# A change to a kernel

A Trainium2 kernel in Tile. Each change is traced through the code before it is run; then its result is given, and at the end why.

## The inputs

From the reference program:

~~~python
D_MODEL = 1024
BATCH = 1
SEQ = 256
DEPTH = 2
GRID_W = 64
CTX_LEN = 256
EPS = 1e-6
N_HEADS = 8
HEAD_DIM = 64
V_DIM = 2 * HEAD_DIM
QK_W = N_HEADS * 2 * HEAD_DIM
ATTN_W = N_HEADS * V_DIM
ROPE_HALF = HEAD_DIM // 2
ROPE_BASE = 10000.0
Q_BLOCK = 128
POOL_SIZES = (2, 4, 8, 16)
N_POOL_GROUPS = 4
POOL_W = D_MODEL
POOL_G = POOL_W // N_POOL_GROUPS
CONV_W = D_MODEL
CONV_K = 3
N_BRANCH = 3
N_MOD = 6
N_KEYS = 128
N_EXPERTS = N_KEYS * N_KEYS
PEER_HEADS = 8
PEER_TOPK = 16
PEER_QDIM = 256
PEER_HALF = PEER_QDIM // 2
PEER_CHUNK = 128
Q_OFF = 0
K_OFF = Q_OFF + QK_W
V_OFF = K_OFF + QK_W
POOL_OFF = V_OFF + ATTN_W
CIN_OFF = POOL_OFF + POOL_W
CB_OFF = CIN_OFF + CONV_W
CC_OFF = CB_OFF + CONV_W
GATE_OFF = CC_OFF + CONV_W
IN_W = GATE_OFF + N_BRANCH * D_MODEL
RET_HEADS = (3 * D_MODEL // 8) // HEAD_DIM
MOBA_HEADS = (3 * D_MODEL // 8) // HEAD_DIM
CONV_GROUPS = (D_MODEL // 4) // HEAD_DIM
RET_WIDTH = RET_HEADS * HEAD_DIM
MOBA_WIDTH = MOBA_HEADS * HEAD_DIM
def setup_inputs(seed=0):
    out = dict(first_inputs(seed))
    for name, value in second_inputs(seed + 1).items():
        if name != "x":
            out[name + "_2"] = value
    return out
def setup_inputs(seed=0):
    import zlib
    import numpy as np
    out = dict(_drawn_inputs(seed))
    spreads = {}
    factors = {'q_norm_g': 4.801,
     'k_norm_g': 4.751,
     'attn_norm_g': 3.327,
     'pool_scale': 2.853,
     'ffn1_norm_2': 4.408,
     'mix_norm_2': 2.769,
     'conv_b_2': 3.161,
     'conv_ln_g_2': 34.615,
     'conv_ln_b_2': 31.696,
     'ffn2_norm_2': 5.445,
     'final_norm_2': 7.434}
    for name, (base, spread) in spreads.items():
        noise = np.random.default_rng([zlib.crc32(name.encode()), seed]).standard_normal(out[name].shape)
        drawn = base * np.exp(spread * noise) if base else spread * noise
        out[name] = __import__('jax').numpy.asarray(drawn.astype(out[name].dtype))
    for name, factor in factors.items():
        out[name] = (out[name] * factor).astype(out[name].dtype)
    return out
~~~

## The kernel

This version passes the check below. Parts that the changes do not touch are left out, as marked.

~~~python
import math
from contextlib import ExitStack
import numpy as np
import concourse.bass as bass
import concourse.tile as tile
from concourse import mybir
from concourse._compat import with_exitstack
F32 = mybir.dt.float32
F32R = mybir.dt.float32r
F16 = mybir.dt.float16
I32 = mybir.dt.int32
U32 = mybir.dt.uint32
# ... lines 13 to 16 left out
NL = 2
# ... lines 18 to 32 left out
XA, XB = 6,1
GATES = (4, 5, 6, 7, 0, 1, 2, 3)
EARLY = 6
P2 = 1500
def mod_slots(ct, b):
    return (16 + (ct - 1) * 2 + b - 1,) if ct and b else ()
def gate_slots(k, b):
    i = 2 * k + b
    return (30, 31) if i == 0 else (31 + i,) if i < 9 else ()
LATE = [i for i in range(16, 118) if i % 2 or i % 20 == 0]
def mod_late(i):
    n = LATE.index(i)
    return (0, 40 + n) if n < 8 else (1, n - 8)
START = ([("mod", 0, u) for u in (0, 1, 2, 3, 8, 9, 10, 11, 4, 5)] + [("conv", 0, 0)] + [("mod", 0, u) for u in (6, 7)]
         + [("conv", 0, 1)] + [("mod", 0, u) for u in (12, 13, 14, 15)] + [("conv", 0, 2)])
def ffn_down(n):
    return [] if n in (0, NFF - 1) else [n - 1] if n < NFF else [NFF - 2, NFF - 1]
def plan():
    order = []
    def qkv(l, p):
        for u in range(2):
            order.append(("v", l, p * 2 + u))
        for u in range(4):
            order.append(("qk", l, p * 4 + u))
    order.extend(START)
    for l in range(NL):
        for ct in range(8):
            for b in range(3):
                if l or ct:
                    order.append(("conv", l, ct * 3 + b))
                if l == 0:
                    order.extend(("modt", 0, n) for n in mod_slots(ct, b))
        for k, n in enumerate(GATES):
            for b, u in enumerate((("gate", l, 16 + n), ("co", l, n))):
# ... lines 67 to 86 stand in the diff
            order.append(("wq", l, u))
        for i in range(128):
            order.append(("u", l, i))
            if l == 0 and i in LATE:
                order.append(("modt",) + mod_late(i))
        for i in range(128):
            order.append(("vv", l, i))
    for l in range(NL):
        def ffn(w):
            for n in range(NFF + 1):
                if n < NFF:
                    order.append(("f%dg" % w, l, n))
                    order.append(("f%du" % w, l, n))
                for u in ffn_down(n):
                    order.append(("f%dd" % w, l, u))
        ffn(1)
        for u in range(7):
            order.append(("t2", l, u))
        for u in range(24):
            order.append(("n2", l, u))
        for u in O2_ORDER:
# ... lines 108 to 113 stand in the diff
    def __init__(self, nc, pool, order, arrays, raw_bufs=5, hl_bufs=3, ahead=2):
        self.nc, self.pool, self.order, self.arrays = nc, pool, order, arrays
        self.rb, self.hb, self.ahead = raw_bufs, hl_bufs, ahead
        self.side = None
        self.more, self.limit = (None, 0), 0
        self.own = {}
        self.p = self.nd = self.ns = self.nh = 0
        self.raw, self.hi, self.hl = {}, {}, {}
        self.pool_every = 0
        self.pre = {}
    def _ap(self, i):
        k, l, u = self.order[i]
        a = self.arrays[k]
        return a[l, u]
    def extend(self, pool, bufs, upto):
        self.more, self.limit = (pool, bufs), self.order.index(upto)
    def early(self, pool, units):
        for key in units:
            i = self.order.index(key)
            assert i >= self.nd
            self.pre[i] = pool
    def early_load(self, key):
        i = self.order.index(key)
        raw = self.pre[i].tile([128, 1024], F32, name="er", bufs=1)
        a = self._ap(i)
        self.nc.sync.dma_start(raw[:, :a.shape[1]], a)
        self.pre[i] = (self.pre[i], raw, a.shape[1])
    def early_split(self, key):
        pool, raw, w = self.pre[self.order.index(key)]
        h = pool.tile([128, 1024], F32R, name="eh", bufs=EARLY)
        self.nc.scalar.activation(h[:, :w], raw[:, :w], AF.Copy)
        lo = pool.tile([128, 1024], F32R, name="el", bufs=EARLY)
        self.nc.vector.tensor_sub(lo[:, :w], raw[:, :w], h[:, :w].bitcast(F32))
        self.pre[self.order.index(key)] = (h, lo)
# ... lines 148 to 150 left out
        live = [x[2] for x in self.raw.values()]
        pool, bufs = self.more
# ... lines 153 to 157 left out
        t = (pool if extra else self.pool).tile([128, 1024], F32, name="raw", bufs=bufs if extra else self.rb)
        self.nc.sync.dma_start(t[:, :w], a)
        self.raw[i] = (t, w, extra)
# ... lines 161 to 172 left out
    def _low(self, i):
# ... lines 174 to 176 left out
        on_pool = self.pool_every and i % self.pool_every == 0
# ... lines 178 to 182 left out
    def _split(self, i):
        return self.order[i][0] != "modt" and i not in self.pre
    def pump(self, ahead=None):
        n = len(self.order)
        ahead = self.ahead if ahead is None else ahead
        while self.ns < n and sum(k >= self.p for k in self.hl) < ahead:
            self._loads()
            while self.nh < min(n, self.nd) and sum(k >= self.p for k in self.hi) < 2:
# ... lines 191 to 193 left out
            if self._split(self.ns):
                self._low(self.ns)
            self.ns += 1
        self._loads()
    def _loads(self):
        while self.nd < len(self.order) and self._load(self.nd):
            self.nd += 1
    def next(self, kind, l, u, ahead=None):
        assert self.order[self.p] == (kind, l, u), (self.order[self.p], (kind, l, u))
# ... lines 203 to 213 left out
class Side:
# ... lines 215 to 218 left out
        self.slot = [0.0] * 4
# ... lines 220 to 281 left out
    def tick(self, dt):
        self.now += dt
        while True:
            while any(x[0] <= self.now for x in self.lates):
# ... lines 286 to 304 left out
    def drain(self):
        while self.lanes or self.lates:
            self.step()
@with_exitstack
def tile_dit_peer_conformer(ctx: ExitStack, tc: tile.TileContext, A, out):
    nc = tc.nc
    consts = ctx.enter_context(tc.tile_pool(name="consts", bufs=1))
    strm = ctx.enter_context(tc.tile_pool(name="strm", bufs=2))
    psum = ctx.enter_context(tc.tile_pool(name="psum", bufs=4, space=bass.MemoryType.PSUM))
# ... lines 314 to 316 left out
        return psum.tile([128, 512], F32, name="pA", bufs=4)
# ... lines 318 to 320 left out
        return psum.tile([128, 512], F32, name="pB", bufs=4)
    W = Stream(nc, strm, plan(), A)
# ... lines 323 to 373 left out
    def mod_unit(l, c, u, bank):
# ... lines 375 to 377 left out
        h, lo = W.next("mod", l, c * 4 + u)
# ... lines 379 to 394 left out
    def mod_tile(l, n, S, junk):
        raw = W.next("modt", l, n)
# ... lines 397 to 426 left out
    def two_rows(pool, upd, halves, tiles, ss, bufs=2):
# ... lines 428 to 439 left out
    def norm_rows(pool, tiles, ss, bufs=2, act=True):
# ... lines 441 to 452 left out
        xfs, held = {}, {}
# ... lines 454 to 509 left out
    def tproj(key, X, T, bank=None, mid=None):
        h, lo = W.next(*key)
# ... lines 512 to 524 left out
    def ktile_acc(acc, kind, l, units, stat_of, first, last):
        for k, u in enumerate(units):
            end = last and k == len(units) - 1
            w = W.next(kind, l, u)
# ... lines 529 to 536 left out
    def mixer(l, kp, norm_ctx=None, convs=None):
        last = l == NL - 1
        lam_init = 0.8 - 0.6 * math.exp(-0.3 * l)
        T = 256 if last else 512
        nt = T // 128
        ns = T // 256
        with ExitStack() as st:
# ... lines 544 to 550 left out
            ups = [mp.tile([128, ns, 272], F32, name=f"upad{i}") for i in range(2)]
# ... lines 552 to 572 left out
            if l == 0:
                W.extend(phase.enter_context(tc.tile_pool(name="raw1", bufs=1)), XB, ("gate", 0, 16 + GATES[0]))
# ... lines 575 to 585 left out
            for ct in range(8):
# ... lines 587 to 594 left out
                nc.vector.tensor_mul(u[:, :, 8:264], ph[:, :T].rearrange("p (s t) -> p s t", t=256),
                                     cs.rearrange("p (s t) -> p s t", t=256))
                pb = proj(2)
                y = m1.tile([128, ns, 256], F32, name="tmpb", bufs=2)
                nc.vector.tensor_scalar(y, u[:, :, 7:263], pc(l, "cw", ct), None, op0=OP.mult)
                for k in (1, 2):
                    nc.vector.scalar_tensor_tensor(y, u[:, :, 7 + k:263 + k], pc(l, "cw", k * 8 + ct), y,
                                                   op0=OP.mult, op1=OP.add)
                yf = y.rearrange("p s t -> p (s t)")
                nc.vector.scalar_tensor_tensor(yf, yf, 0.5, pb[:, :T], op0=OP.mult, op1=OP.mult)
                split(CG[0][:, ct], CG[1][:, ct], yf)
                if l == 1 and ct < 2:
                    norm_ctx[ct]()
                if l == 1 and ct == 2:
                    W.pool_every = 0
                if l == 0 and ct == 0:
                    nc.scalar.activation(S, S, AF.Silu)
                    nc.gpsimd.dma_start(sb_d, S[0:1].rearrange("p s k -> p (s k)"))
            tables()
            def sig(pool, key, tag="sig"):
                p = tproj(key, X, T)
                g = pool.tile([128, T], F32, name=tag, bufs=2 if tag == "sig" else 4)
                nc.scalar.activation(g, p[:, :T], AF.Tanh, scale=0.5)
                use("a", T)
                return g
            for k, n in enumerate(GATES):
                g = sig(m1, ("gate", l, 16 + n))
                md(gate_slots(k, 0))
                pco = tproj(("co", l, n), CG, T)
                md(gate_slots(k, 1))
                nc.vector.scalar_tensor_tensor(merged[:, n], g, 1.0, pco[:, :T], op0=OP.add, op1=OP.mult)
# ... lines 626 to 632 stand in the diff
                def post_a(t):
                    busy.add(t)
                    n0 = 256 if (last and t >= 2) else 0
                    g0 = n0 // 64
                    ng = 8 - g0
                    q = qk[t]
                    s2 = m2.tile([128, 512], F32, name="qsq", bufs=1)
                    nc.scalar.activation(s2[:, n0:], q[:, n0:], AF.Square)
                    yield "a", 512
                    s8 = tiny.tile([128, 8], F32, name="s8", bufs=4)
                    nc.vector.tensor_reduce(s8[:, g0:], s2[:, n0:].rearrange("p (g d) -> p g d", d=64), axis=AX.X, op=OP.add)
                    nc.vector.tensor_scalar(s8[:, g0:], s8[:, g0:], 1.0 / 64, EPS, op0=OP.mult, op1=OP.add)
# ... lines 645 to 651 stand in the diff
                    q = qk[t]
                    q3 = q[:, n0:].rearrange("p (g d) -> p g d", d=64)
                    nc.vector.tensor_mul(q3, q3, R.pop(("p", t))[:, :, None].to_broadcast([128, ng, 64]))
                    k0 = n0 // 256
                    q4 = q[:, n0:].rearrange("p (q g d) -> p q g d", d=64, g=4)
                    if t < 2:
                        s2 = m2.tile([128, 512], F32, name="qsq", bufs=1)
                        b2 = s2.rearrange("p (q g d) -> p q g d", d=64, g=4)
                        for hf in range(2):
                            nc.vector.tensor_mul(b2[:, :, :, hf * 32:hf * 32 + 32], q4[:, :, :, 32 - hf * 32:64 - hf * 32],
# ... lines 662 to 671 stand in the diff
                    QT[hh] = [m2.tile([128, T], F32R, name="qt" + x, bufs=2) for x in "HL"]
                    KT[hh] = [m2.tile([128, 512], F32R, name="kt" + x, bufs=2) for x in "HL"]
                    bs = []
                    for c, n in ((cq, nt), (ck, 4)):
                        b = bankB()
                        for t in range(n):
                            nc.tensor.transpose(b[:, t * 128:(t + 1) * 128], qk[t][:, c], ident)
                        bs.append(b[:, :n * 128])
                    pre_done.add((p, hh))
                    yield "e", 0
                    for dst, b in zip((QT[hh], KT[hh]), bs):
                        yield from split2(*dst, b, 512)
                def scores(hh, s, qts):
                    k0 = 256 * s
                    nk = 512 - k0
                    nq = len(qts)
                    bs = [bankB() for _ in range(2)]
                    for n, qt in enumerate(qts):
                        q0 = s * 256 + qt * 128
                        for a_, b_, st, en in ((0, 0, True, False), (0, 1, False, False), (1, 0, False, True)):
                            for i in range(2):
                                r = slice(i * 64, i * 64 + 64)
                                nc.tensor.matmul(bs[i][:, n * nk:(n + 1) * nk], QT[hh][a_][r, q0:q0 + 128],
                                                 KT[hh][b_][r, k0:512], start=st, stop=en)
                    yield "e", 0
                    sm = tiny.tile([128, 4, 2, 2], F32, name="sm", bufs=4)
                    e = m2.tile([128, 2, 2, 256], F32, name="e", bufs=3)
                    ev = e.rearrange("p i a b -> p i (a b)")
# ... lines 700 to 706 stand in the diff
                            nc.scalar.activation(ev[:, i, c], bs[i][:, c], AF.Exp, bias=sm[:, 1, i, n:n + 1],
                                                 scale=0.125, accum_out=sm[:, 2, i, n:n + 1])
                    yield "a", 1400 * nq * nk // 512
                    nc.vector.reciprocal(sm[:, 3, :, :nq], sm[:, 2, :, :nq])
                    nc.vector.tensor_scalar(sm[:, 3, 1, :nq], sm[:, 3, 1, :nq], nlam, None, op0=OP.mult)
                    for n, qt in enumerate(qts):
                        c = slice(n * nk, (n + 1) * nk)
                        nc.vector.tensor_scalar(ev[:, 0, c], ev[:, 0, c], sm[:, 3, 0, n:n + 1], None, op0=OP.mult)
                        nc.vector.scalar_tensor_tensor(ev[:, 0, c], ev[:, 1, c], sm[:, 3, 1, n:n + 1], ev[:, 0, c],
                                                       op0=OP.mult, op1=OP.add)
                        E[hh, s, qt] = ev[:, 0, c]
                    yield "v", 1200 * nq * nk // 512 + 200
                def trans(hh, s):
                    nkt = 4 - 2 * s
                    AT[hh, s] = [m2.tile([128, nkt, 256], F32R, name=f"at{s}{x}") for x in "HL"]
                    bs = []
                    for k2 in range(nkt // 2):
                        b = bankB()
                        for j in range(2):
                            for qt in range(2):
                                kk = (k2 * 2 + j) * 128
                                nc.tensor.transpose(b[:, j * 256 + qt * 128:j * 256 + qt * 128 + 128],
                                                    E[hh, s, qt][:, kk:kk + 128], ident)
                        bs.append(b.rearrange("p (j q) -> p j q", j=2))
                    yield "e", 0
                    for k2, br in enumerate(bs):
                        yield from split2(*[x[:, k2 * 2:k2 * 2 + 2] for x in AT[hh, s]], br, 512)
                def outp(hh, s):
                    nkt = 4 - 2 * s
                    if hh not in OT:
                        OT[hh] = m2.tile([128, T], F32, name="ot", bufs=4)
                        SQ[hh] = m2.tile([128, T], F32, name="sq", bufs=1)
                    po = bankB()
                    for kt in range(nkt):
                        vt = s * 2 + kt
                        e0 = hh * 128
                        mm3(po[:, :256], (vh[:, vt, e0:e0 + 128], vl[:, vt, e0:e0 + 128]),
                            (AT[hh, s][0][:, kt], AT[hh, s][1][:, kt]), kt == 0, kt == nkt - 1)
                    c = slice(s * 256, s * 256 + 256)
                    yield "e", 0
                    nc.scalar.activation(SQ[hh][:, c], po[:, :256], AF.Square)
                    nc.scalar.activation(OT[hh][:, c], po[:, :256], AF.Copy)
                    yield "a", 600
                def sums(hh):
                    pr = bankB()
                    for t in range(nt):
                        nc.tensor.matmul(pr[:, t:t + 1], SQ[hh][:, t * 128:(t + 1) * 128], ones, start=True, stop=True)
                    yield "e", 0
                    r = R[hh] = tiny.tile([128, nt], F32, name=f"rs{nt}")
# ... lines 756 to 762 stand in the diff
                        nc.tensor.transpose(pb[:, t * 128:(t + 1) * 128], R[hh][:, t:t + 1].to_broadcast([128, 128]), ident)
                    an = OT[hh]
                    yield "e", 0
                    nc.vector.scalar_tensor_tensor(an, OT[hh], ang, pb[:, :T], op0=OP.mult, op1=OP.mult)
                    yield "v", T
                    attns[2 * p + hh] = an
                if not last:
                    steps = [(post_a, 0), (post_a, 1), (post_b, 0), (post_a, 2), (post_b, 1), (post_a, 3), (post_b, 2), (post_b, 3), (pre, 0), (scores, 0, 0, (0,)), (scores, 0, 1, (0, 1)), (scores, 0, 0, (1,)), (pre, 1), (trans, 0, 1),
                             (scores, 1, 0, (0,)), (trans, 0, 0), (outp, 0, 1), (scores, 1, 1, (0, 1)), (outp, 0, 0),
                             (scores, 1, 0, (1,)), (sums, 0), (trans, 1, 1), (cast, 0), (trans, 1, 0), (outp, 1, 1),
                             (outp, 1, 0), (sums, 1), (cast, 1)]
                else:
                    steps = [(post_a, 0), (post_a, 1), (post_b, 0), (post_a, 2), (post_b, 1), (post_a, 3), (post_b, 2), (post_b, 3), (pre, 0), (scores, 0, 0, (0,)), (pre, 1), (scores, 0, 0, (1,)), (scores, 1, 0, (0,)), (trans, 0, 0),
                             (scores, 1, 0, (1,)), (outp, 0, 0), (trans, 1, 0), (sums, 0), (outp, 1, 0), (cast, 0),
                             (sums, 1), (cast, 1)]
                at = {}
                def seen(k):
                    return lambda: k in emitted
                def after(*keys):
                    return lambda: max(at.get(k, INF) for k in keys)
                for f, *a in steps:
                    hh = a[0]
                    if f is post_a:
                        d = (0.0, lambda: not busy, 0, 0.0, 0.8, 0.0)
                    elif f is post_b:
                        d = (after((post_a, hh)), lambda: not busy, 0, 0.0, 0.8, 0.0)
                    elif f is pre:
                        d = (after(*((post_b, t) for t in range(4))), seen((p - 1, "s", hh)), 2, 0.0, 1.3, 213.0 * (nt + 4))
                    elif f is scores:
                        s_, nq = a[1], len(a[2])
                        d = (after((pre, hh)), lambda: live[0] < 3 and (p - 1, "s", 1) in emitted, 2, 0.0, 1.3,
                             6 * nq * (512 - 256 * s_) / 2.4)
# ... lines 795 to 800 left out
                    elif f is sums:
                        d = (after(*((outp, hh, z) for z in range(ns))), None, 1, 0.0, 0.6, 107.0 * nt)
                    else:
                        d = (after((sums, hh)), None, 1, 0.0, 1.0, 213.0 * nt)
# ... lines 805 to 821 left out
            emitted = {(-1, "s", 0), (-1, "s", 1), (-1, "o", 1), (-1, "c")}
            merged_ = set()
            live = [0]
            attns, pre_done = {}, set()
            def qkv(p):
                nv = 3 if last else 2
                while p >= nv and (p - nv, "o", 1) not in emitted:
                    side.step()
                vh = m2.tile([128, 4, 256], F32R, name="vh", bufs=nv)
                vl = m2.tile([128, 4, 256], F32R, name="vl", bufs=nv)
                bv = [bankA() for _ in range(2)]
                wv = [W.next("v", l, p * 2 + u, 1) for u in range(2)]
                for t in range(4):
                    c = slice(t * 128, t * 128 + 128)
                    for d in range(8):
                        j = (d % 4) * 256
                        mm3(bv[t // 2][:, t % 2 * 256:t % 2 * 256 + 256], (X[0][:, d, c], X[1][:, d, c]),
                            [x[:, j:j + 256] for x in wv[d // 4]], d == 0, d == 7)
                        tick(3 * 256 / 2.4)
                for i in range(2):
                    split(vh[:, 2 * i:2 * i + 2], vl[:, 2 * i:2 * i + 2], bv[i].rearrange("p (t e) -> p t e", t=2))
                    use("a", 512)
                    use("v", 512)
                bk = [bankA() for _ in range(4)]
                for u in range(4):
                    h, lo = W.next("qk", l, p * 4 + u)
                    for t in range(4):
                        n0 = 256 if (last and t >= 2) else 0
                        for j in range(2):
                            d = u * 2 + j
                            c = slice(t * 128, t * 128 + 128)
                            w0 = j * 512
# ... lines 854 to 860 stand in the diff
                    n0 = 256 if (last and t >= 2) else 0
                    q = m2.tile([128, 512], F32, name=f"qk{t}", bufs=2) if last else hres[t // 2][:, (t % 2) * 512:(t % 2) * 512 + 512]
                    if t % 2:
                        nc.vector.tensor_copy(q[:, n0:], bk[t][:, n0:])
                    else:
                        nc.scalar.activation(q[:, n0:], bk[t][:, n0:], AF.Copy)
                    use("v" if t % 2 else "a", 512 - n0)
                    qk.append(q)
                return qk, vh, vl
            def finish(g):
                while side.active(g):
                    side.step()
            def gates(n, tag="sig"):
                return [sig(m2, ("gate", l, n + j), tag) for j in range(2)]
            def merge(p, gs=None):
                gs = gs or gates(2 * p)
                finish(gens[p])
                for j in range(2):
                    n = 2 * p + j
                    g = gs[j]
                    nc.vector.scalar_tensor_tensor(g, g, 1.0, attns.pop(n), op0=OP.add, op1=OP.mult)
                    nc.gpsimd.tensor_add(merged[:, n], merged[:, n], g)
                    use("v", T)
                    use("p", T)
                merged_.add(p)
            def chain(n, PL):
                lo_w = (2, 4, 8, 16)[n] // 2
                hi_w = lo_w - 1
                for j in range(2):
                    u = ups[j]
                    yield (0.0, lambda: (n, j) in pooled, 0, 0.0, 0.0, 0.0)
                    c_, a0, a1 = u, 0, 272
                    for lev in range(n + 1):
                        nx = m2.tile([128, ns, 272], F32, name=f"ps{lev % 2}")
                        b0, b1 = (1, 0) if lev == 0 else (1 << (lev - 1), 1 << (lev - 1))
                        nc.gpsimd.tensor_add(nx[:, :, a0 + b0:a1 - b1], c_[:, :, a0:a1 - b0 - b1], c_[:, :, a0 + b0 + b1:a1])
                        a0, a1 = a0 + b0, a1 - b1
                        c_ = nx
                    m = m2.tile([128, ns, 272], F32, name=f"ps{(n + 1) % 2}")[:, :, 0:256]
                    yield (side.use("p", (n + 1) * 280 * ns), None, 0, 0.0, 0.0, 0.0)
                    nc.vector.scalar_tensor_tensor(m, c_[:, :, 8:264], 1.0 / (2 * lo_w), u[:, :, 8:264], op0=OP.mult, op1=OP.subtract)
                    for e0, ew, ic in ((0, lo_w, 0), (256 - hi_w, hi_w, 8)):
                        if ew == 0:
                            continue
                        ed = icnt[:, n * 16 + ic:n * 16 + ic + ew]
                        nc.gpsimd.tensor_mul(m[:, :, e0:e0 + ew], c_[:, :, 8 + e0:8 + e0 + ew], ed[:, None, :].to_broadcast([128, ns, ew]))
                        nc.gpsimd.tensor_sub(m[:, :, e0:e0 + ew], m[:, :, e0:e0 + ew], u[:, :, 8 + e0:8 + e0 + ew])
                    side.use("v", 256 * ns)
                    yield (side.use("p", 200), None, 0, 0.0, 0.0, 0.0)
                    plh, pll = [z[:, j].rearrange("p (s t) -> p s t", t=256) for z in PL]
                    nc.scalar.activation(plh, m, AF.Copy)
                    yield (side.use("a", T), None, 0, 0.0, 0.0, 0.0)
                    nc.vector.tensor_sub(pll, m, plh.bitcast(F32))
                    side.use("v", T)
            pooled = set()
            gens = []
            def start(p):
# ... lines 918 to 924 stand in the diff
                    use("a", T)
                    use("v", T)
            for n in range(4):
                PL = [m2.tile([128, 2, T], F32R, name="plH"), m2.tile([128, 2, T], F32R, name="plL")]
                for j in range(2):
                    ct = 2 * n + j
                    pp = tproj(("pool", l, ct), X, T)
                    u = ups[j]
                    nc.scalar.activation(u[:, :, 8:264], pp[:, :T].rearrange("p (s t) -> p s t", t=256), AF.Copy)
                    use("a", T)
                    pooled.add((n, j))
# ... lines 936 to 946 stand in the diff
                for g in gs:
                    nc.vector.tensor_scalar(g, g, 0.5, 0.5, op0=OP.mult, op1=OP.add)
                    use("v", T)
                finish(ch)
                h, lo = W.next("pw", l, n)
                for j in range(2):
                    pp = bankA()
                    for c in range(2):
                        o = c * 256 + j * 128
                        mm3(pp[:, :T], (h[:, o:o + 128], lo[:, o:o + 128]), (PL[0][:, c], PL[1][:, c]), c == 0, c == 1)
                    tick(6 * T / 2.4)
                    tm = gs[j]
                    nc.vector.scalar_tensor_tensor(tm, pp[:, :T], pc(l, "psc", 2 * n + j), gs[j], op0=OP.mult, op1=OP.mult)
# ... lines 960 to 967 stand in the diff
                    d = u * 2 + j
                    ts = slice(t * 128, t * 128 + 128)
                    mm3(bk[t], (X[0][:, d, ts], X[1][:, d, ts]),
                        [x[:, j * 512:(j + 1) * 512] for x in w], d == 0, d == 7)
                    tick(3 * 512 / 2.4)
            bks = []
            for c in range(2 if last else 1):
                bks.append([bankA() for _ in range(nt)])
                for u in range(3):
                    w = W.next("wo", l, c * 4 + u)
                    for t in range(nt):
                        wo_mm(t, u, w, c, bks[c])
            merge(3, g3)
            side.drain()
            cur["side"] = W.side = None
            W.pool_every = 0
            phase.close()
            keys = kp.enter_context(tc.tile_pool(name=f"keys{l}", bufs=1, side="right")).tile([128, 16, 128], F32, name="keys")
            m3 = phase.enter_context(tc.tile_pool(name=f"mixc{l}", bufs=1))
            hs = list(hres)
            if not last:
                W.own[W.order.index(("wq", l, 0))] = (m3, 1)
                for i in range(2):
                    nc.sync.dma_start(hres[i], A["x"][i * 128:(i + 1) * 128, :])
                for i in range(2):
                    t = m3.tile([128, D], F32, name=f"hcw{i}")
                    nc.scalar.dma_start(t, A["ctx"][i * 128:(i + 1) * 128, :])
                    hs.append(t)
            for n in (6, 7):
                split(X[0][:, n, :T], X[1][:, n, :T], merged[:, n])
            rows = [gate_row(m3, l, 2, s) for s in range(ns)]
            for i in range(0, 16, 4):
                nc.scalar.dma_start(keys[:, i:i + 4].rearrange("p a b -> p (a b)"), A["keys"][l][:, i * 128:(i + 4) * 128])
            ss = [new_ss() for _ in range(ns)]
            def upd(t, c):
                h_update(m3, ss[t // 2], t, bks[c][t], slice(c * 512, c * 512 + 512), c, rows[t // 2], hs[t])
            if last:
                held = [W.next("wo", l, c * 4 + 3, 1) for c in range(2)]
                for t in range(nt):
                    for c in range(2):
                        wo_mm(t, 3, held[c], c, bks[c])
            else:
                w = W.next("wo", l, 3)
                for t in range(nt):
                    wo_mm(t, 3, w, 0, bks[0])
                for t in range(nt):
                    upd(t, 0)
                bks.append([bankA() for _ in range(nt)])
                held = {}
                for u in range(4):
                    held[u] = W.next("wo", l, 4 + u)
                    for t in range(nt if u < 2 else 0):
                        wo_mm(t, u, held[u], 1, bks[1])
                def last_mm(t=nt - 1):
                    for u in (2, 3):
                        wo_mm(t, u, held[u], 1, bks[1])
                for t in range(nt - 1):
                    last_mm(t)
            early = []
            def fill(u, s):
                if u == s == 0:
                    for i in range(2):
                        nc.scalar.dma_start(hc_d[i], hs[2 + i])
                if s == 0:
                    early.append((bankA(), W.next("wq", l, u, 2 - u)))
                wq_mm(*early[u], slice(s * 256, s * 256 + 256))
            seg_tail(m3, ns, upd, (0, 1) if last else (1,), hs, ss, mod_ab(l, "n2g", 3), "AABBBBAA" if last else "BBBB",
                     *((None, None) if last else (fill, last_mm)))
            phase.close()
            return keys, early
    def wq_mm(p, w, cs):
        for d in range(8):
            mm3(p[:, cs], [x[:, d * 128:(d + 1) * 128] for x in w], [x[:, d, cs] for x in X], d == 0, d == 7)
            tick(3 * 256 / 2.4)
    def seg_tail(pool, ns, upd, halves, hs, ss, ab, banks, fill=None, then=None):
        xs = two_rows(pool, upd, halves, hs[0:2], ss[0], 2 if fill is None else 4)
        def rest(*ts):
            for t in ts:
                for dh in halves:
# ... lines 1047 to 1053 stand in the diff
        rest(2)
        norm_cols(pool, xs, ab[0], 0, 3, banks, then)
        rest(3)
        xs = norm_rows(pool, hs[2:4], ss[1], 4)
        for k in range(2):
            fill(k, 0)
        norm_cols(pool, xs, ab[1], 256)
        for k in range(2):
            fill(k, 1)
    iota16 = consts.tile([128, 16], F32, name="iota16")
    nc.gpsimd.iota(iota16, pattern=[[1, 16]], base=0, channel_multiplier=0, allow_small_or_imprecise_dtypes=True)
    def peer(l, hcp, kp, keys, early):
        last = l == NL - 1
        T = 256 if last else 512
        nt = T // 128
        ns = T // 256
        TB = 32
        ntb = T // TB
        CI = 2048 // T
        gel_d = [dram.tile([128, CI, T], F32, name=f"gel{l}_{c}") for c in range(128 // CI)]
        g_d = dram.tile([ntb, 128, 128, TB], F32, name=f"gmat{l}")
        hs = list(hres)
        later = None
        with ExitStack() as st:
            pp = st.enter_context(tc.tile_pool(name=f"peer{l}", bufs=1))
            IT = pp.tile([128, 2, T], F16, name="IT")
            GT = pp.tile([128, 2, T], F16, name="GT")
            GN = pp.tile([128, nt, 128], F32, name="GN")
            IN = pp.tile([128, nt, 2, 128], F32, name="IN")
            iota = pp.tile([128, 128, 2], F16, name="iota")
            nc.gpsimd.iota(iota, pattern=[[1, 128], [0, 2]], base=0, channel_multiplier=0, allow_small_or_imprecise_dtypes=True)
            iotac = pp.tile([128, 128], F16, name="iotac")
# ... lines 1086 to 1096 left out
            sv = tk.tile([128, nt, 16, 16], F32, name="sv")
            si = tk.tile([128, nt, 16, 16], U32, name="si")
            qs = {}
            def topk_keys():
                for c in range(16):
                    while c not in qs or (c < 2 and c + 1 not in qs):
# ... lines 1103 to 1105 left out
                    for t in range(nt):
# ... lines 1107 to 1109 left out
                    for t in range(nt):
# ... lines 1111 to 1124 left out
            side = cur["side"] = W.side = Side(24 * T / 2.4 / (nt + 1.3), ring)
            side.add(select())
            W.pool_every = 1
# ... lines 1128 to 1132 left out
            def route():
                for t in range(nt):
# ... lines 1135 to 1169 left out
                sm = tk.tile([128, nt, 8], F32, name="smx")
                for t in range(nt):
# ... lines 1172 to 1174 left out
                for t in range(nt):
# ... lines 1176 to 1180 left out
                for i in range(3):
                    b = bankB()
                    for t in range(nt):
# ... lines 1184 to 1192 left out
                W.pool_every = 0
# ... lines 1194 to 1215 left out
                for q in range(0, T // 4, 2):
# ... lines 1217 to 1229 left out
                    pend.extend((q + j, Am[:, 4 * j:4 * j + 4], Bm[:, :, 2 * j:2 * j + 2]) for j in range(2))
# ... lines 1231 to 1236 left out
            nsteps = nt * (2 + TKW * 13.2) + 4 + T // 4 + 2 + (13 + AY if l == 0 else 0)
            side.period = 112 * 24 * T / 2.4 / nsteps
            W.pool_every = PE_R
# ... lines 1240 to 1261 left out
            GB = 2 if not last else 4
            for i in range(128):
# ... lines 1264 to 1268 left out
                h, lo = W.next("u", l, i)
# ... lines 1270 to 1285 left out
                if i == 118:
                    side.drain()
                    cur["side"] = W.side = None
# ... lines 1289 to 1294 left out
                if i == 122:
                    rows = [gate_row(vp, l, 5, s) for s in range(ns)]
                if i == 125:
                    wmul(0)
            acc = [[None, None] for _ in range(nt)]
            for t in range(nt):
# ... lines 1301 to 1303 left out
            if not last:
# ... lines 1305 to 1316 left out
            for i in range(128):
# ... lines 1318 to 1324 left out
                hl = W.next("vv", l, i, 1 if i >= 126 else None)
# ... lines 1326 to 1329 left out
                for t in range(nt):
                    vmm(t, i, w, hl)
            def last_mm(t=nt - 1):
# ... lines 1333 to 1335 left out
            for t in range(nt if last else nt - 1):
                last_mm(t)
            ss = [new_ss() for _ in range(ns)]
# ... lines 1339 to 1341 left out
            ab = mod_ab(l + 1, "n1g", 0) if not last else [(pc(0, "f1g"), None)]
            seg_tail(vp, ns, upd, (0, 1), hs, ss, ab, "AABBBBAA" if last else "AAAA", None, None if last else last_mm)
        if not last:
# ... lines 1345 to 1348 left out
            def ctx_cols():
                with tc.tile_pool(name="nctx", bufs=1) as np_:
# ... lines 1351 to 1373 left out
    def ffn(l, w, g, early=()):
        with ExitStack() as st:
# ... lines 1376 to 1379 left out
            for n in range(NFF + 1):
# ... lines 1381 to 1393 left out
                if k >= 0 and k % 2 == 0 and k // 2 < len(early):
                    W.early_load(early[k // 2])
                if k > 0 and k % 2 and k // 2 < len(early):
                    W.early_split(early[k // 2])
# ... lines 1398 to 1452 left out
    def mixer2(l, b2, g, ep):
        dec, msk, blk2, blk64, VP = b2
        with ExitStack() as st:
# ... lines 1456 to 1460 left out
            side = cur["side"] = W.side = Side(P2, ring)
# ... lines 1462 to 1674 left out
            for c in range(6):
                kind, w = "mr"[c // 3], c % 3
                bk = [bankA() for _ in range(2)]
                for u in range(4):
                    h, lo = W.next("n2", l, c * 4 + u)
# ... lines 1680 to 1728 left out
            for n, kt in enumerate(O2_ORDER):
                while kt not in done:
# ... lines 1731 to 1734 left out
            cur["side"] = W.side = None
# ... lines 1736 to 1738 left out
        with tc.tile_pool(name=f"m2t{l}", bufs=1) as tp:
            seg2_tail(tp, upd, g, "AABBBBAA")
    with tc.tile_pool(name="nrm0", bufs=1) as np_, tc.tile_pool(name="raw0", bufs=1) as rp:
        W.extend(rp, XA, ("conv", 0, 3))
        W.own = {W.order.index(("conv", 0, b)): (rp, 3) for b in range(3)}
# ... lines 1744 to 1746 left out
        W.pump()
# ... lines 1748 to 1754 left out
        def rows_of(s):
            xs.extend(norm_rows(np_, hs[2 * s:2 * s + 2], sx[s], 4, False))
# ... lines 1757 to 1777 left out
        convs, held = [], []
        def half(b, k):
            if k == 0:
                held.append(W.next("conv", 0, b))
# ... lines 1782 to 1790 left out
        after = {("mod", 0): [(stats, 0)], ("mod", 1): [(stats, 1)], ("mod", 2): [(rows_of, 0), (stats, 2)], ("mod", 3): [(stats, 3)],
                 ("mod", 8): [(finish,)], ("mod", 9): [(rows_of, 1)], ("mod", 10): [(flip, 0, bankA), (flip, 1, bankA)],
                 ("mod", 11): [(flip, 2, bankA), (flip, 3, bankA), (finish,), (scale_cols, 0), (place, 0), (place, 1), (parts, 0)],
                 ("mod", 4): [(place, 2), (parts, 1)], ("mod", 5): [(place, 3), (parts, 2), (parts, 3)],
                 ("mod", 12): [(finish,)], ("mod", 15): [(flip, 4, bankA), (flip, 5, bankB)],
                 ("conv", 2): [(finish,), (scale_cols, 1), (place, 4), (place, 5), (flip, 6, bankB), (parts, 4), (place, 6), (flip, 7, bankB),
# ... lines 1797 to 1808 left out
        W.pool_every = 0
# ... lines 1810 to 1814 left out
    with tc.tile_pool(name="hcp", bufs=1) as hcp:
# ... lines 1816 to 1819 left out
    with tc.tile_pool(name="b2", bufs=1) as b2p:
# ... lines 1821 to 1837 left out
        for l in range(NL):
            ep = ExitStack()
            early = [("t2", l, u) for u in range(EARLY)]
            W.early(ep.enter_context(tc.tile_pool(name=f"early{l}", bufs=1, side="right")), early)
# ... lines 1842 to 1859 left out
def layout(inp):
# ... lines 1861 to 1885 left out
    a["gate"] = tr(w[:, :, 7168:10240])
# ... lines 1887 to 1950 left out
def build(nc, arrays):
    A = {}
    for n, v in arrays.items():
        A[n] = nc.dram_tensor("in_" + n, v.shape, mybir.dt.from_np(v.dtype), kind="ExternalInput").ap()
# ... lines 1955 to 1966 left out
~~~

## The check

Each version is built for the chip and then run in the instruction-level simulator with its race detector on. The run must end, and the outputs must be finite and agree with the reference within bounds. A version can fail by a data race, a semaphore race, a deadlock, NaN or inf, wrong values, a read of memory that it has not written, or a refusal by the build. The simulator fills memory that was never written with NaN and refuses most reads of bytes that still belong to an earlier tile. Tile gives a tile its slot at its first write; tiles of one tag take their slots in the order in which the code first writes them, while other ready work may be reordered; a deadlock over slots is found when the kernel is built. The race detector takes semaphore waits and drains, with what follows from them, as order. Queue order serves between TensorE's matmuls and transposes, except in the row-tile case below; on another engine it does not order a compute instruction's write after an earlier compute instruction's read, whatever the distance. It also counts as data races, when nothing orders them, two engines on one PSUM bank and 32-partition quadrant, reads included; two matmuls from different row tiles of one tiling mode into one bank and quadrant; and two Pool instructions in which different Q7 cores both read or both write the same 16 partitions, the cores being counted from each operand's start partition. A wait on an engine's compute instruction covers its earlier compute instructions. Most reads of SBUF or PSUM bytes last written under another tensor's name are refused, padding included.

## Change 1, to the kernel above

~~~diff
--- before.py
+++ after.py
@@ -67,20 +67,23 @@
                 order.append(u)
                 if l == 0:
                     order.extend(("modt", 0, m) for m in gate_slots(k, b))
-        qkv(l, 0)
+        lead = LEAD[l]
+        for p in range(lead):
+            qkv(l, p)
         for p in range(4):
             for j in range(2):
                 order.append(("pool", l, 2 * p + j))
-            if p < 3:
-                qkv(l, p + 1)
-            if p == 3:
-                order.extend(("gate", l, 4 + j) for j in range(2))
+            merges = MERGES[l][p]
+            order.extend(("gate", l, 2 * m + j) for m in merges[0] for j in range(2))
+            if p + lead < 4:
+                qkv(l, p + lead)
+            order.extend(("gate", l, 2 * m + j) for m in merges[1] for j in range(2))
             order.extend(("gate", l, 8 + 2 * p + j) for j in range(2))
+            order.extend(("gate", l, 2 * m + j) for m in merges[2] for j in range(2))
             if p == 3:
                 order.extend(("gate", l, 6 + j) for j in range(2))
             order.append(("pw", l, p))
-            if 0 < p < 3:
-                order.extend(("gate", l, 2 * p - 2 + j) for j in range(2))
+            order.extend(("gate", l, 2 * m + j) for m in merges[3] for j in range(2))
         for u in WO_ORDER[l]:
             order.append(("wo", l, u))
         for u in range(16):
@@ -108,6 +111,10 @@
             order.append(("o2", l, u))
         ffn(2)
     return order
+LEAD = (1, 2)
+NO = ((), (), (), ())
+MERGES = ((NO, NO, ((0,), (), (), ()), ((1,), (2,), (), ())),
+          (NO, ((), (), (), (0,)), ((), (), (), (1,)), ((), (2,), (), ())))
 WO_ORDER = ((0, 1, 2, 3, 4, 5, 6, 7), (0, 1, 2, 4, 5, 6, 3, 7))
 O2_ORDER = (3, 4, 6, 7, 5, 0, 1, 2)
 class Stream:
@@ -626,7 +633,7 @@
             phase.close()
             m2 = phase.enter_context(tc.tile_pool(name=f"mixb{l}", bufs=1))
             side = cur["side"] = W.side = Side(2000 if not last else 1400, ring)
-            W.pool_every = 3
+            W.pool_every = 0 if last else 3
             def attn(p, qk, vh, vl):
                 QT, KT, E, AT, OT, SQ, R = {}, {}, {}, {}, {}, {}, {}
                 busy = set()
@@ -645,7 +652,7 @@
                     busy.discard(t)
                     yield "v", 600
                     R["p", t] = root(s8[:, g0:], ng)
-                    yield "p", 100
+                    yield "p", 80 * ng
                 def post_b(t):
                     n0 = 256 if (last and t >= 2) else 0
                     ng = 8 - n0 // 64
@@ -662,10 +669,10 @@
                                                  RS[:, t, :, None, hf * 32:hf * 32 + 32].to_broadcast([128, 2, 4, 32]))
                         nc.vector.tensor_mul(q4, q4, RC[:, t, :, None, :].to_broadcast([128, 2, 4, 64]))
                         nc.vector.tensor_add(q, q, s2)
-                        yield "v", 2200
+                        yield "v", 2500
                     else:
                         nc.vector.tensor_mul(q4, q4, g2[:, k0:, None, :].to_broadcast([128, 2 - k0, 4, 64]))
-                        yield "v", 1000 - 500 * k0
+                        yield "v", 1150 - 575 * k0
                 def pre(hh):
                     cq = slice(hh * 128, hh * 128 + 128)
                     ck = slice(256 + hh * 128, 256 + hh * 128 + 128)
@@ -700,7 +707,7 @@
                     for i in range(2):
                         nc.vector.tensor_reduce(sm[:, 0, i, :nq], bs[i].rearrange("p (n k) -> p n k", k=nk), axis=AX.X, op=OP.max)
                     nc.vector.tensor_scalar(sm[:, 1, :, :nq], sm[:, 0, :, :nq], -0.125, None, op0=OP.mult)
-                    yield "v", 1100 * nq * nk // 512 + 100
+                    yield "v", 1250 * nq * nk // 512 + 100
                     for i in range(2):
                         for n in range(nq):
                             c = slice(n * nk, (n + 1) * nk)
@@ -756,7 +763,7 @@
                     nc.vector.tensor_scalar(r, pr[:, :nt], 1.0 / 128, EPS, op0=OP.mult, op1=OP.add)
                     yield "v", 50
                     root(r, nt)
-                    yield "p", 100
+                    yield "p", 100 + 80 * nt
                 def cast(hh):
                     pb = bankB()
                     for t in range(nt):
@@ -854,7 +861,7 @@
                             mm3(bk[t][:, n0:512], (X[0][:, d, c], X[1][:, d, c]),
                                 (h[:, w0 + n0:w0 + 512], lo[:, w0 + n0:w0 + 512]), d == 0, d == 7)
                         tick(6 * (512 - n0) / 2.4)
-                while p and (p - 1, 1) not in pre_done:
+                while p and (p - 1 - last, 1) not in pre_done and p > last:
                     side.step()
                 qk = []
                 for t in range(4):
@@ -918,7 +925,8 @@
                 g = attn(p, *qkv(p))
                 gens.append(g)
                 side.add(g)
-            start(0)
+            for p in range(LEAD[l]):
+                start(p)
             def merged_split(a, b):
                 for k in range(a, b):
                     split(X[0][:, k, :T], X[1][:, k, :T], merged[:, k])
@@ -936,11 +944,15 @@
                     if j == 0:
                         ch = chain(n, PL)
                         side.add(ch)
-                if n < 3:
-                    start(n + 1)
-                if n == 3:
-                    merge(2)
+                for m in MERGES[l][n][0]:
+                    merge(m)
+                if n + LEAD[l] < 4:
+                    start(n + LEAD[l])
+                for m in MERGES[l][n][1]:
+                    merge(m)
                 gs = gates(8 + 2 * n)
+                for m in MERGES[l][n][2]:
+                    merge(m)
                 if n == 3:
                     g3 = gates(6, "ot")
                     merged_split(0, 3)
@@ -960,8 +972,8 @@
                     nc.gpsimd.tensor_add(merged[:, 2 * n + j], merged[:, 2 * n + j], tm)
                     use("v", T)
                     use("p", T)
-                if 0 < n < 3:
-                    merge(n - 1)
+                for m in MERGES[l][n][3]:
+                    merge(m)
             merged_split(3, 6)
             def wo_mm(t, u, w, c, bk):
                 for j in range(2):
@@ -1047,7 +1059,7 @@
                     upd(t, dh)
         if fill is None:
             norm_cols(pool, xs, ab[0], 0, 2 if ns == 2 else 3, banks, then)
-            W.pool_every = 0 if ns == 1 else 2
+            W.pool_every = 0
             W.pump(3)
             rest(*range(2, 2 * ns))
             return
~~~

### Trace

1. The diff in order:
   - `plan()`: the `qkv` blocks and merge-gate units of the weight stream are placed by `LEAD` and `MERGES`.
   - `LEAD`, `NO` and `MERGES` are new module tables.
   - `W.pool_every` becomes 0 for the last layer in the mixer.
   - The yield costs in `post_a`, `post_b`, `scores` and `sums` change as numbers only.
   - `qkv`: the `pre_done` wait loosens for the last layer. It guards tags `qk0..qk3`.
   - `start` runs for `range(LEAD[l])`.
   - The pool loop's merges come from `MERGES`. Tags `sig` and `ot` and the tile `merged` are involved.
   - `seg_tail`: `pool_every` becomes 0 there in every case.

2. Does `W.next` still meet its order assertion in layer 0?
   - LEAD is 1, so the plan emits qkv(0).
   - p=0: pool 0,1, qkv(1), gates 8,9, pw 0.
   - p=1: pool 2,3, qkv(2), gates 10,11, pw 1.
   - p=2: pool 4,5, gates 0,1, qkv(3), gates 12,13, pw 2.
   - p=3: pool 6,7, gates 2,3, no qkv because 3+1 is not below 4, gates 4,5, gates 14,15, gates 6,7, pw 3.
   - The kernel at n=2 runs `merge(0)`, which calls `gates(0)`, then `start(3)`, `gates(12)` and pw. At n=3 it runs `merge(1)`, `merge(2)`, `gates(14)`, `gates(6, "ot")` and pw.
   - After the loop, `merge(3, g3)` fetches nothing. The sequences are equal.

3. The same for layer 1, where LEAD is 2.
   - Plan: qkv(0), qkv(1). p=0 has pool 0,1, qkv(2), gates 8,9, pw 0. p=1 has pool, qkv(3), gates 10,11, pw 1, gates 0,1. p=2 has pool, gates 12,13, pw 2, gates 2,3. p=3 has pool, gates 4,5, gates 14,15, gates 6,7, pw 3.
   - Kernel: `start(0)`, `start(1)`, then `start(2)` at n=0 and `start(3)` at n=1. `merge(0)` comes after pw 1, `merge(1)` after pw 2, and `merge(2)` before `gates(14)`. They match.
   - Each unit occurs once, so `self.order.index` still finds one place. `LEAD` stands below `plan` but is bound before `plan()` is called inside the kernel function.

4. Does the loosened wait let a `qk` tile be taken too early? The line is `while p and (p - 1 - last, 1) not in pre_done and p > last:`.
   - Layer 0 has `last` = 0, so p=1 waits for (0,1), p=2 for (1,1) and p=3 for (2,1). This matters because q there is a single slice of `hres`, and it is unchanged.
   - Layer 1: p=0 and p=1 do not wait, p=2 waits for (0,1) and p=3 for (1,1). There `q = m2.tile([128, 512], F32, name=f"qk{t}", bufs=2)`.
   - p=0 takes slot 0 and p=1 slot 1. p=2 reuses slot 0 after `pre_done.add((p, hh))` for p=0, hh=1, which follows the last transposes of q. Two buffers cover two live groups.

5. Do the `vh` and `vl` slots hold in layer 1? `nv` is 3. p=0, 1 and 2 take three slots, and p=3 waits in `while p >= nv and (p - nv, "o", 1) not in emitted` for group 0's last output. Those counts are unchanged, so the pool size does not grow.

6. Can the wait loops spin for ever?
   - p=2 in layer 1 needs pre(0,1), whose condition is `seen((p - 1, "s", hh))`, that is (-1,"s",1), which is preset.
   - p=3 needs pre(1,1), which needs (0,"s",1), and group 0 is free to reach it.
   - It also needs (0,"o",1), which does not rest on a merge as far as the printed lines show. The conditions of `trans` and `outp` are in lines left out.
   - In layer 0, `start(3)` follows `merge(0)`. It needs (1,"o",1) and pre(2,1), which are reachable as before.

7. Two groups of layer 1 can now be in their `post` phase together. Does the `s8` tag with 4 buffers close a cycle?
   - Suppose group 0 has three or four `s8` tiles outstanding and group 1's `post_a` asks for a fifth. Its `tensor_reduce` waits for the first tile's release.
   - The printed reader of that tile is `nc.vector.tensor_mul(q3, q3, R.pop(("p", t))...)`, which needs only q and the root result. It does not need the single `qsq` buffer nor the fifth `s8`.
   - The printed data dependencies by themselves give no cycle. Scratch inside `root` is in lines left out.

8. `qsq` has one buffer shared by `post_a` and `post_b` of both groups. In `post_b` the tile is written and read by `tensor_add(q, q, s2)` with no yield between. In `post_a` the reduce follows one yield, so another group may create the next `qsq` first. That next write waits for the reduce, which by data needs only its own square and an `s8` slot. By step 7 that slot is freed without `qsq`. Closed as far as data dependencies go.

9. `busy` and `R` are local to each `attn` call, so keys ("p", t) of two groups do not collide. Across groups, `QT` and `KT` with 2 buffers are held by `seen((p - 1, "s", hh))`. Scores are held by `live[0] < 3 and (p - 1, "s", 1) in emitted`, against 3 `e` buffers. Both still apply with p=0 and p=1 active.

10. Does the later merge in layer 0 overrun `ot` (4 buffers)?
    - Groups 0 and 1 hold four tiles, and group 2's first `outp` needs `merge(0)`. Formerly `merge(0)` came at the end of n=1; now it comes after the pools of n=2.
    - Group 2 was already active before `merge(0)` in the old order, so the same situation arose. The set `merged_` is filled by `merge`, and its reader is not printed.
    - By data alone, the slot's release rests on the merge's `scalar_tensor_tensor`, which needs `sig` and a finished attention, not the fifth tile.
    - At n=3 groups 0, 1 and 2 are merged before `gates(6, "ot")`, so g3's two plus group 3's two make four.

11. Does `sig` with 2 buffers hold? `gs` occupies both from `gates(8 + 2 * n)` until the pw use. No entry of `MERGES` uses index 2, so no merge lies between. Index 0 and 1 merges use their pair before `gs` is created, and index 3 merges follow its last read.

12. Are the values of `merged` complete when split? `merged_split(0, 3)` needs merges 0 and 1 and pools 0 and 1. In layer 0 `merge(1)` now runs at the head of n=3, before that call. X is overwritten there after every `tproj` on X, gates 14, 15, 6 and 7 included. `merged_split(3, 6)` comes after merge 2 and pool 2. The adds to `merged` only move in time; within each `merged[:, n]` their order is unchanged.

13. With `pool_every = 0`, `on_pool` is falsy and no modulo by zero is reached, because `self.pool_every and ...` short-circuits. The low parts leave Pool. The Trainium skill's SBUF page gives VectorE its own read and write access, so the operands stay legal. The cost numbers move only the interleaving, and dependencies are tracked by the framework.

14. The riskiest access is the second-slot write of `qk{t}` by group 1 in layer 1 and the reuse of group 0's slot by group 2. It is closed by `bufs=2` together with the wait for `(p - 2, 1)`. What remains open is the unseen part of `Side`, with more groups active at once. No printed line leads to a fault, so the forecast is a pass.

Verdict before the run: it passes the check (chance of passing: 82 in 100).

### Result

The version passed the check. It also gave the right result on a Trainium2 chip.

## Why change 1 passed

A near version deadlocked:

~~~text
DeadlockException: Deadlock detected!
Tile sig_5003 (needed by I-5004, InstActivation from kernel.py::624) is waiting for a slot of tag 'sig' (without tag= or offset=, a tile's tag is its name) of pool 'mixb0' (bufs=2); all of that tag's slots are held by sig_4859, sig_4928.
Tile raw_5097 (needed by I-5098, InstDMACopy from kernel.py::166) is waiting for a slot of tag 'raw' (without tag= or offset=, a tile's tag is its name) of pool 'strm' (bufs=5); all of that tag's slots are held by raw_4727, raw_4810, raw_4865, raw_4934, raw_5009.
[cut]
~~~

From that version to this one:

~~~diff
--- before.py
+++ after.py
@@ -114,5 +114,5 @@
 LEAD = (1, 2)
 NO = ((), (), (), ())
-MERGES = ((NO, NO, ((0,), (), (), ()), ((1,), (), (2,), ())),
+MERGES = ((NO, NO, ((0,), (), (), ()), ((1,), (2,), (), ())),
           (NO, ((), (), (), (0,)), ((), (), (), (1,)), ((), (2,), (), ())))
 WO_ORDER = ((0, 1, 2, 3, 4, 5, 6, 7), (0, 1, 2, 4, 5, 6, 3, 7))
~~~

The tightest place is the two-slot tag `sig`. `gs = gates(8 + 2 * n)` fills both slots, and they free only after the pool block's last reads: the `scalar_tensor_tensor` on `gs[j]` and the `tensor_add` of `tm` into `merged`, both behind the `pw` matmuls. A merge without its own gates makes two more `sig` tiles through `gs = gs or gates(2 * p)`. In this version every third list in `MERGES` is empty, so none is made in between. `merge(3, g3)` brings gates placed under tag `ot`.

The near version's last layer 0 entry was `((1,), (), (2,), ())`. Its `merge(2)` ran after `gates(14)`, so the first tile of `gates(4)` had to wait. The message matches: `sig_5003` in `mixb0` waits on `sig_4859` and `sig_4928`, likely the `gates(14)` pair. Their last reads need `pw`, which stands behind gates 4 to 7 in the weight order. The message also shows `raw_5097` waiting with all five `raw` slots held, so the stream had stalled too; which unit it carries is not printed.

The rules come from the message and the task's statement on Tile: a slot must be released before reuse, and tiles of one tag are first written in code order; they close the cycle here because the kernel runs under `tc.manual_schedule()`, where each engine issues its instructions in the order written. Here `((1,), (2,), (), ())` puts `merge(2)` before `gates(14)`.

The trace in hindsight. The forecast was right. Step 11 decided it: both `sig` slots belong to `gs` until the `pw` use, and no `MERGES` entry fills the third list. The near version's deadlock is exactly the case it excluded, though step 14 named the `qk{t}` reuse as riskiest instead. 

The recount of steps 2 and 3 agrees with the plan and the loop in both layers. Steps 6, 7 and 10 leaned on left-out lines: the conditions of `trans` and `outp`, the inside of `root`, and the reader of `merged_`. The clean build settles the slot-cycle doubts for this schedule, and the right result on the chip settles the values there.

To carry over. When a change moves calls that create tiles of a small shared tag, list that tag's first writes and last reads in code order, and check that no new tile is asked for while all its slots are held by tiles whose last read waits for that new tile's write or for work behind it, by data, by the written engine order or through an in-order weight stream.
